# A change to a kernel

A Trainium2 kernel in raw Bass for eight cores. Each change is traced through the code before it is run; then its result is given, and at the end why.

## The inputs

From the reference program:

~~~python
D_MODEL = 2048
BATCH = 2
SEQ = 8192
DEPTH = 1
D_MIX = D_MODEL
HEAD_DIM = 128
D_A = D_MIX // 2
D_B = D_MIX - D_A
N_HEADS_A = D_A // HEAD_DIM
CHUNK = 128
CONV_W = 3
D_FF = 5632
D_IN = 2 * D_A + 3 * D_B
LN_EPS = 1e-5
ALPHA = float((2 * DEPTH) ** 0.25)
BETA = float((8 * DEPTH) ** -0.25)
def setup_inputs(seed: int = 0) -> dict:
    key = jax.random.key(seed)
    ks = jax.random.split(key, 24)
    f32 = jnp.float32
    n = lambda k, shape, s: jax.random.normal(k, shape, f32) * s
    L = DEPTH
    return {
        "x": jax.random.normal(ks[0], (BATCH, SEQ, D_MODEL), f32),
        "ffa_gate": n(ks[1], (L, D_MODEL, D_FF), D_MODEL ** -0.5),
        "ffa_up": n(ks[2], (L, D_MODEL, D_FF), D_MODEL ** -0.5),
        "ffa_down": n(ks[3], (L, D_FF, D_MODEL), BETA * D_FF ** -0.5),
        "ln_a_g": 1.0 + n(ks[4], (L, D_MODEL), 0.01),
        "ln_a_b": n(ks[5], (L, D_MODEL), 0.01),
        "w_in": n(ks[6], (L, D_MODEL, D_IN), D_MODEL ** -0.5),
        "b_in": n(ks[7], (L, D_IN), 0.01),
        "w_s": n(ks[8], (L, N_HEADS_A, CHUNK, CHUNK), 0.5 * CHUNK ** -0.5),
        "b_s": 1.0 + n(ks[9], (L, N_HEADS_A, CHUNK), 0.01),
        "ln_v_g": 1.0 + n(ks[10], (L, D_A), 0.01),
        "ln_v_b": n(ks[11], (L, D_A), 0.01),
        "conv_w": n(ks[12], (L, CONV_W, D_B), CONV_W ** -0.5),
        "w_out": n(ks[13], (L, D_MIX, D_MODEL), BETA * D_MIX ** -0.5),
        "b_out": n(ks[14], (L, D_MODEL), 0.01),
        "ln_m_g": 1.0 + n(ks[15], (L, D_MODEL), 0.01),
        "ln_m_b": n(ks[16], (L, D_MODEL), 0.01),
        "ffc_gate": n(ks[17], (L, D_MODEL, D_FF), D_MODEL ** -0.5),
        "ffc_up": n(ks[18], (L, D_MODEL, D_FF), D_MODEL ** -0.5),
        "ffc_down": n(ks[19], (L, D_FF, D_MODEL), BETA * D_FF ** -0.5),
        "ln_c_g": 1.0 + n(ks[20], (L, D_MODEL), 0.01),
        "ln_c_b": n(ks[21], (L, D_MODEL), 0.01),
    }
~~~

## The kernel

This version passes the check below. Parts that the changes do not touch are left out, as marked.

~~~python
import numpy as np
import concourse.bass as bass
import concourse.mybir as mybir
from concourse.bass_utils import run_bass_kernel_spmd
F32 = mybir.dt.float32
BF16 = mybir.dt.bfloat16
AF = mybir.ActivationFunctionType
ALU = mybir.AluOpType
ALPHA = float(2.0 ** 0.25)
LN_EPS = 1e-5
D, F, SEQ, BATCH, NCORES = 2048, 5632, 8192, 2, 8
DA = D // 2
DB = D - DA
NH = DA // 128
NG = DB // 128
DIN = 2 * DA + 3 * DB
KD = D // 128
NTOK = BATCH * SEQ // NCORES
NP = 2
TP = NTOK // NP
HALO = 2
C0 = 8
W = C0 + TP
TWO = ((C0, 512), (C0 + 512, 512))
THREE = tuple((C0 - HALO + 342 * i, 342) for i in range(3))
assert 3 * 342 == TP + HALO
GROUPS = (2, 3, 3, 3)
FIRST = (0, 2, 5, 8)
LASTG = len(GROUPS) - 1
RING = 49152
NSEM = 6
LAG = 2
NPAIR = KD // 2
LNAT = (3, 4, 6, 7, 9, 10, 12, 13)
SKEW = (("g", 0, 0), ("u", 0, 0), ("g", 1, 0), ("g", 0, 1), ("u", 0, 1), ("g", 1, 1), ("u", 1, 0), ("u", 1, 1))
OCG = ((0, 1, 2, 3), (1, 2, 3, 0))
COLS = {}
NCC = 0
for _nm, _n in (("lnag", KD), ("lnmg", KD), ("lnab", KD), ("lnmb", KD), ("lncg", KD), ("lncb", KD), ("bout", KD),
                ("bu", NH), ("bB", NG), ("bC", NG), ("bX", NG), ("cw", 3 * NG), ("gv", NH), ("bv", NH), ("hm", 1)):
    COLS[_nm] = NCC
    NCC += _n
HID = 12 * W * 2
WORK = HID + 4 * 3 * 342 * 4
Y0, U0 = 0, 8 * TP * 2
VG0 = U0 + 4 * 512 * 4
NB0 = VG0 + 4 * 512 * 4
H0 = 16 * TP * 2
assert NB0 + 4 * 512 * 2 <= WORK and H0 + 2 * W * 4 <= WORK and 2 * 4096 >= 2 * TP * 4
def subs(P, w):
    return THREE if (P, w) == (0, "a") else TWO
class Prog:
    def __init__(self, seen):
        self.seen = seen
        self.table, self.count, self.owner = {}, {}, {}
        nc = self.nc = bass.Bass("TRN2", target_bir_lowering=False)
        dt = lambda n, s: nc.dram_tensor(n, s, F32, kind="ExternalInput")
# ... lines 58 to 67 left out
        self.outT = nc.dram_tensor("outT", [D, NTOK], F32, kind="ExternalOutput")
        sb = nc.alloc_sbuf_tensor
        self.res = sb("res", [128, KD, W], F32)
        self.act = sb("act", [128, KD, W], BF16)
        self.work = sb("work", [128, WORK // 2], BF16)
        self.ring = sb("ring", [128, RING // 2], BF16)
        self.rbsq = sb("rbsq", [128, 2, 4, 512], BF16)
        self.rs = sb("rs", [128, 512], F32)
        self.cpp = sb("cppsb", [128, NCC], F32)
        self.cpa = sb("cpasb", [128, 4 * KD], F32)
        self.k2 = sb("k2", [128, NH, 128], F32)
        self.wT = sb("wTbf", [128, NH * 128], BF16)
        self.vrow = sb("vrow", [128, DA], BF16)
        self.ones_m = sb("ones_m", [128, 128], BF16)
        self.ones_1 = sb("ones_1", [128, 128], BF16)
        self.st = sb("vstat", [128, 16, 6], F32)
        self.sm = sb("vsmall", [128, 8, 16], F32)
        self.carry = sb("carry", [128, NG, 2], F32)
        self.ps = [nc.alloc_psum_tensor(f"ps{i}", [128, 512], F32) for i in range(8)]
        flat = self.res[:].rearrange("p k n -> p (k n)")
        self.wst = flat[:, 0:NH * 128]
        self.ones_f = flat[:, 1024:1152]
        self.brow = [flat[0:1, 2048 + 1024 * i:3072 + 1024 * i] for i in range(3)]
        self.bmid = flat[0:1, 6144:6656].bitcast(BF16)
        self.blow = flat[0:1, 6656:7168].bitcast(BF16)
        sem = nc.alloc_semaphore
        self.s_acc = sem("acc_done")
        self.s_act = sem("act_done")
        self.s_dve = sem("dve_done")
        self.s_mask = sem("mask_done")
        self.s_sum = sem("pair_sums_done")
        self.s_pan = [sem(f"panel{i}_loaded") for i in range(NSEM)]
        self.s_x = {(P, si): sem(f"x{P}{si}_act_loaded") for P in range(NP) for si in range(len(subs(P, "a")))}
        self.s_xres = {(P, si): sem(f"x{P}{si}_res_loaded") for P in range(NP) for si in range(len(subs(P, "a")))}
        self.s_out = {(P, s): sem(f"out{P}{s}_stored") for P in range(NP) for s in range(2)}
        self.s_cpp = sem("cols_loaded")
        self.s_bvin = sem("bvin_loaded")
        self.s_bs = sem("bs_loaded")
        self.s_ws = sem("ws_loaded")
        self.s_vrow = sem("vrow_placed")
        self.panels = []
        self.panel_no = {}
        self.lay_panels()
        self.nbank = 0
        self.nstat = 0
        self.freed = {}
        self.bank_of = {}
        self.slot_of = {}
        self.pend = []
        self.ngroup = 0
    def mark(self, sem, *names):
        n = self.count[sem] = self.count.get(sem, 0) + 1
        for nm in names:
            assert self.owner.setdefault(nm, sem) == sem, nm
            self.table[nm] = n
        return 1
    def at(self, *name):
        return self.seen[name] if self.seen else 1
    def hid(self, k, c, n):
        return self.work[:, k * W + c:k * W + c + n]
    def wf(self, off, n):
        return self.work[:, off // 2:off // 2 + 2 * n].bitcast(F32)
    def sg(self, si, mm, n):
        return self.wf(HID + 4 * n * (4 * si + mm), n)
    def y(self, slot, c, n):
        o = Y0 // 2 + slot * TP + c - C0
        return self.work[:, o:o + n]
    def u(self, hh):
        return self.wf(U0 + 2048 * hh, 512)
    def vg(self, tc):
        return self.wf(VG0 + 2048 * tc, 512)
    def nb(self, tc):
        return self.work[:, NB0 // 2 + 512 * tc:NB0 // 2 + 512 * (tc + 1)]
    def hrow(self, g):
        return self.wf(H0 + 4 * W * (g % 2), W)
    def conv(self, g):
        flat = self.rbsq[:].rearrange("p s c n -> p (s c n)")
        return flat[:, 2 * TP * (g % 2):2 * TP * (g % 2 + 1)].bitcast(F32)
    def col(self, name, i=0):
        o = COLS[name] + i
        return self.cpp[:, o:o + 1]
# ... lines 149 to 155 left out
        before = [i for i, p in enumerate(self.panels) if p["last"] and p["lo"] < hi and lo < p["hi"]]
# ... lines 157 to 164 left out
        for P in range(NP):
# ... lines 166 to 182 left out
                    self.add_panel((P, "X", half), win[:, b + 2 * DB:b + 2 * DB + 256], KD, 256)
                    self.add_panel((P, "B", half), win[:, b:b + 256], KD, 256)
                for key, cg in ((0, 0), (1, 1), (2, 2), (3, 3), (4, 0)):
                    self.add_panel((P, "O", key), wo[:, cg * 512:(cg + 1) * 512], KD, 512)
    def x_cols(self, P, c, n):
        o = HALO + P * TP + c - C0
        return self.xT.ap()[:, o:o + n].rearrange("(k p) n -> p k n", p=128)
    def sp(self):
        sp = self.nc.sync
        sp.dma_start(out=self.cpp[:], in_=self.cpp_d.ap()).then_inc(self.s_cpp, 16)
        sp.dma_start(out=self.brow[0], in_=self.bvin_d.ap()).then_inc(self.s_bvin, 16)
        sp.dma_start(out=self.wst, in_=self.wsT_d.ap()).then_inc(self.s_ws, 16)
        sp.dma_start(out=self.k2[:].rearrange("p h t -> p (h t)"), in_=self.bs_d.ap().partition_broadcast(128)).then_inc(self.s_bs, 16)
        sp.wait_ge(self.s_dve, self.at("bias_low"))
        sp.dma_start(out=self.vrow[1:2, :], in_=self.bmid).then_inc(self.s_vrow, 16)
        sp.dma_start(out=self.vrow[2:3, :], in_=self.blow).then_inc(self.s_vrow, 16)
        sp.wait_ge(self.s_vrow, 32)
        sp.wait_ge(self.s_dve, self.at("wT"))
        sp.wait_ge(self.s_acc, self.at("rw", 1))
        for si, (c, n) in enumerate(THREE):
            sp.dma_start(out=self.res[:, :, c:c + n], in_=self.x_cols(0, c, n)).then_inc(self.s_xres[0, si], 16)
        for P in range(NP):
            for s, (c, n) in enumerate(TWO):
                for q in range(4):
                    sp.wait_ge(self.s_act, self.at("ln_out", P, "c", s, 4 * q + 3))
                    o = P * TP + c - C0
                    dst = self.outT.ap()[512 * q:512 * (q + 1), o:o + n].rearrange("(k p) n -> p k n", p=128)
                    sp.dma_start(out=dst, in_=self.res[:, 4 * q:4 * q + 4, c:c + n]).then_inc(self.s_out[P, s], 16)
                if P + 1 < NP:
                    sp.wait_ge(self.s_out[P, s], 64)
                    sp.dma_start(out=self.res[:, :, c:c + n], in_=self.x_cols(P + 1, c, n)).then_inc(self.s_xres[P + 1, s], 16)
        for s in range(2):
            sp.wait_ge(self.s_out[NP - 1, s], 64)
    def pool_x(self, P, si):
        c, n = subs(P, "a")[si]
        self.nc.gpsimd.dma_start(out=self.act[:, :, c:c + n], in_=self.x_cols(P, c, n)).then_inc(self.s_x[P, si], 16)
    def pool(self):
        pool = self.nc.gpsimd
        self.pool_x(0, 0)
        for n, p in enumerate(self.panels):
            self.pool_sums(max([self.at("panel_used", i) for i in p["before"]], default=0))
            for i in p["before"]:
                pool.wait_ge(self.s_acc, self.at("panel_used", i))
            pool.dma_start(out=p["view"], in_=p["src"].rearrange("(k p) n -> p k n", p=128)).then_inc(self.s_pan[n % NSEM], 16)
            if n == 1:
                self.pool_x(0, 1)
                self.pool_x(0, 2)
                pool.wait_ge(self.s_ws, 16)
                for h in range(NH):
                    v = self.wst[:, h * 128:(h + 1) * 128]
                    pool.affine_select(out=v, in_=v, pattern=[[1, 128]], compare_op=ALU.is_ge, fill=0.0, base=0,
                                       channel_multiplier=-1).then_inc(self.s_mask, 1)
            if p["key"][1:] == ("c", "d", LASTG, 3) and p["key"][0] + 1 < NP:
                P = p["key"][0] + 1
                pool.wait_ge(self.s_acc, self.at("up", P - 1, "c", 10, 1, 3))
                self.pool_x(P, 0)
                self.pool_x(P, 1)
        self.pool_sums(None)
    def pool_sums(self, used):
        while self.sums:
            P, w, si, q = self.sums[0]
            if used is not None and self.at(*self.made(P, w, si, 2 * q + 1)[0]) > used:
                return
            self.sums.pop(0)
            self.pool_sum(P, w, si, q)
    def made(self, P, w, si, pos):
        if w == "m":
            cc = self.out_order(si)[pos][1]
            return ("out_ps", P, si, cc), ("w_out", P, si, cc), cc
        return ("down_ps", P, w, LASTG, si, pos), ("down", P, w, LASTG, si, pos), pos
    def pool_sum(self, P, w, si, q):
        pool = self.nc.gpsimd
        c, n = subs(P, w)[si]
        ca = self.made(P, w, si, 2 * q)[2]
        slot = (self.sum_no[P, w, si, q]) % 2
        before = self.slot_before[P, w, si, q]
        if before:
            pool.wait_ge(self.s_acc, self.at("sumsq", *before))
        pool.wait_ge(self.s_dve, self.at(*self.made(P, w, si, 2 * q + 1)[1]))
        pool.tensor_tensor(out=self.rbsq[:, slot, 2, 0:n], in0=self.res[:, ca, c:c + n], in1=self.res[:, ca + 1, c:c + n],
                           op=ALU.add).then_inc(self.s_sum, self.mark("sum", ("added", P, w, si, q)))
        pool.wait_ge(self.s_act, self.at("squared", P, w, si, 2 * q + 1))
        pool.tensor_tensor(out=self.rbsq[:, slot, 3, 0:n], in0=self.rbsq[:, slot, 0, 0:n], in1=self.rbsq[:, slot, 1, 0:n],
                           op=ALU.add).then_inc(self.s_sum, self.mark("sum", ("squares_added", P, w, si, q)))
    def take_bank(self, name, sem, *evicted):
        b = self.nbank % 4
        self.nbank += 1
        before = self.freed.get(b)
        self.freed[b] = (sem,) + evicted
        self.bank_of[name] = b
        return self.ps[b], before
    def pe_panel(self, key, first):
        n = self.panel_no[key]
        if first:
            self.nc.tensor.wait_ge(self.s_pan[n % NSEM], 16 * (n // NSEM + 1))
        return n, self.panels[n]["view"]
    def pe(self):
        pe = self.nc.tensor
        pe.wait_ge(self.s_dve, self.at("ones"))
        for P in range(NP):
            self.pe_ffn(P, "a")
            self.pe_mixer(P)
            self.pe_ffn(P, "c")
        self.pe_stat(0)
    def pe_stat(self, keep=LAG):
        pe = self.nc.tensor
        while self.pend and self.pend[0][-1] + keep <= self.ngroup:
# ... lines 290 to 301 left out
            pe.matmul(self.ps[b][:, 0:n], self.ones_m[:], self.rbsq[:, slot, 2, 0:n], start=(q == 0),
                      stop=(q == NPAIR - 1)).then_inc(self.s_acc, self.mark("acc", ("sum", P, w, si, q)))
            pe.wait_ge(self.s_sum, self.at("squares_added", P, w, si, q))
            pe.matmul(self.ps[b + 1][:, 0:n], self.ones_m[:], self.rbsq[:, slot, 3, 0:n], start=(q == 0),
                      stop=(q == NPAIR - 1)).then_inc(self.s_acc, self.mark("acc", ("sumsq", P, w, si, q)))
    def pe_gate_up(self, P, w, kind, j, si):
        pe = self.nc.tensor
        c, n = subs(P, w)[si]
        pn, view = self.pe_panel((P, w, kind, j), si == 0)
        for mm in range(4):
# ... lines 312 to 322 left out
            for k in range(KD):
                if fresh and w == "c":
                    pe.wait_ge(self.s_act, self.at("ln_out", P, "m", si, k))
                i = pe.matmul(ps[:, 0:n], view[:, k, mm * 128:(mm + 1) * 128], self.act[:, k, c:c + n],
                              start=(k == 0), stop=(k == KD - 1))
            i.then_inc(self.s_acc, self.mark("acc", name, ("panel_used", pn)))
            self.pe_stat(0)
    def pe_down(self, P, w, g, cg, si):
# ... lines 331 to 334 left out
        for c4 in range(4):
# ... lines 336 to 340 left out
            for k in range(kk):
                if cc == 0:
                    pe.wait_ge(self.s_dve, self.at("hid", P, w, FIRST[g] + k // 4, si, k % 4))
                i = pe.matmul(ps[:, 0:n], view[:, k, c4 * 128:(c4 + 1) * 128], self.hid(k, c, n), start=(k == 0), stop=(k == kk - 1))
            i.then_inc(self.s_acc, self.mark("acc", name, ("panel_used", pn)))
            self.ngroup += 1
            self.pe_stat()
# ... lines 348 to 375 left out
    def pe_rowsums(self):
        pe = self.nc.tensor
        pe.wait_ge(self.s_mask, NH)
        for i in range(2):
            pe.matmul(self.ps[4 + i][:, 0:512], self.ones_f, self.wst[:, i * 512:(i + 1) * 512], start=True,
                      stop=True).then_inc(self.s_acc, self.mark("acc", ("rw", i)))
            self.freed[4 + i] = (self.s_dve, "k2", 4 * i + 3)
    def pe_mix(self, P, p, s):
        pe = self.nc.tensor
        pe.wait_ge(self.s_dve, self.at("v_norm", P, p, s, 3))
        for hh in range(4):
            h = 4 * p + hh
            pe.wait_ge(self.freed[4 + hh][0], self.at(*self.freed[4 + hh][1:]))
            for tc in range(4):
                i = pe.matmul(self.ps[4 + hh][:, tc * 128:(tc + 1) * 128], self.nb(tc)[:, hh * 128:(hh + 1) * 128],
                              self.wT[:, h * 128:(h + 1) * 128], start=True, stop=True)
            i.then_inc(self.s_acc, self.mark("acc", ("mix", P, p, s, hh)))
            self.freed[4 + hh] = (self.s_dve, "y_mix", P, p, s, hh)
    def pe_mixer(self, P):
        pe = self.nc.tensor
        last = None
        for p, s in ((0, 0), (0, 1), (1, 0), (1, 1)):
            c, n = TWO[s]
            pn, view = self.pe_panel((P, "U", p), s == 0)
            for hh in range(4):
# ... lines 401 to 404 left out
                for k in range(KD):
                    if p == 0 and hh == 0:
                        pe.wait_ge(self.s_act, self.at("ln_out", P, "a", s + 1 if P == 0 else s, k))
                    i = pe.matmul(ps[:, 0:n], view[:, k, hh * 128:(hh + 1) * 128], self.act[:, k, c:c + n],
                                  start=(k == 0), stop=(k == KD - 1))
                i.then_inc(self.s_acc, self.mark("acc", name, ("panel_used", pn)))
                self.pe_stat(0)
                if hh == 1 and last:
# ... lines 413 to 416 left out
            for tc in range(4):
# ... lines 418 to 429 left out
                pe.matmul(ps[:, 0:512], self.ones_1[:], self.vrow[:, p * 512:(p + 1) * 512], start=False,
                          stop=True).then_inc(self.s_acc, self.mark("acc", ("v_ps", P, p, s, tc), ("panel_used", pn)))
            last = (p, s)
        for half in range(4):
            for jq in range(2):
                g = 2 * half + jq
                for kind in ("C", "X"):
                    pn, view = self.pe_panel((P, kind, half), jq == 0)
                    for si, (c, n) in enumerate(subs(P, "a")):
# ... lines 439 to 445 left out
                        for k in range(KD):
                            i = pe.matmul(ps[:, 0:n], view[:, k, jq * 128:(jq + 1) * 128], self.act[:, k, c:c + n],
                                          start=(k == 0), stop=(k == KD - 1))
                        i.then_inc(self.s_acc, self.mark("acc", name, ("panel_used", pn)))
                    if last:
                        self.pe_mix(P, *last)
                        last = None
            for jq in range(2):
                g = 2 * half + jq
                pn, view = self.pe_panel((P, "B", half), jq == 0)
                for s, (c, n) in enumerate(TWO):
# ... lines 457 to 460 left out
                    for k in range(KD):
                        i = pe.matmul(ps[:, 0:n], view[:, k, jq * 128:(jq + 1) * 128], self.act[:, k, c:c + n],
                                      start=(k == 0), stop=(k == KD - 1))
                    i.then_inc(self.s_acc, self.mark("acc", name, ("panel_used", pn)))
        for s in range(2):
            for pos, cc in self.out_order(s):
                self.pe_out(P, s, pos, cc)
    def out_order(self, s):
        return [(4 * i + c4, 4 * cg + c4) for i, cg in enumerate(OCG[s]) for c4 in range(4)]
    def pe_out(self, P, s, pos, cc):
        pe = self.nc.tensor
        c, n = TWO[s]
        c4 = cc % 4
        key = 4 if s == 1 and cc < 4 else cc // 4
        pn, view = self.pe_panel((P, "O", key), c4 == 0 and (s == 0 or key == 4))
        name = ("out_ps", P, s, cc)
        ps, before = self.take_bank(name, self.s_dve, "w_out", P, s, cc)
        if before:
            pe.wait_ge(before[0], self.at(*before[1:]))
        for k in range(KD):
            if pos == 0 and k < 8:
                pe.wait_ge(self.s_dve, self.at("y_a", P, k // 4, s, k % 4))
            elif pos == 0:
                pe.wait_ge(self.s_dve, self.at("y_b", P, k - 8, s))
            i = pe.matmul(ps[:, 0:n], view[:, k, c4 * 128:(c4 + 1) * 128], self.y(k, c, n), start=(k == 0), stop=(k == KD - 1))
        i.then_inc(self.s_acc, self.mark("acc", name, ("panel_used", pn)))
        self.ngroup += 1
        self.pe_stat()
        if pos % 2:
            self.pend.append((P, "m", s, n, pos // 2, self.ngroup))
    def amark(self, *name):
        return self.mark("act", name)
    def act_(self):
        act = self.nc.scalar
        act.wait_ge(self.s_dve, self.at("cols"))
        for P in range(NP):
            self.act_ffn(P, "a", (P - 1, "c", 1) if P else None)
            self.act_mixer(P, (P, "a", len(subs(P, "a")) - 1))
            self.act_ffn(P, "c", (P, "m", 1))
        self.act_ln_head(NP - 1, "c", 1)
        for q in range(KD // 2):
            self.act_ln(NP - 1, "c", 1, q)
    def act_stat(self, P, w, si, pos, cc, *made):
        act = self.nc.scalar
        c, n = subs(P, w)[si]
        slot = self.slot_of[P, w, si, pos // 2]
        act.wait_ge(self.s_dve, self.at(*made))
        before = self.slot_before[P, w, si, pos // 2]
        if before:
            act.wait_ge(self.s_sum, self.at("squares_added", *before))
        act.activation(out=self.rbsq[:, slot, pos % 2, 0:n], in_=self.res[:, cc, c:c + n], func=AF.Square).then_inc(
            self.s_act, self.amark("squared", P, w, si, pos))
    def act_ln_head(self, P, w, si):
        act = self.nc.scalar
        c, n = subs(P, w)[si]
        b = self.bank_of["stat", P, w, si]
        act.wait_ge(self.s_acc, self.at("sum", P, w, si, NPAIR - 1))
        if self.ln_before[P, w, si]:
            act.wait_ge(self.s_dve, self.at("ln_rstd", *self.ln_before[P, w, si]))
        act.activation(out=self.rs[:, 0:n], in_=self.ps[b][:, 0:n], func=AF.Square).then_inc(self.s_act, self.amark("ln_msq", P, w, si))
        act.wait_ge(self.s_dve, self.at("ln_var", P, w, si))
        act.activation(out=self.rs[:, 0:n], in_=self.rs[:, 0:n], func=AF.Sqrt).then_inc(self.s_act, self.amark("ln_std", P, w, si))
    def act_ln(self, P, w, si, q):
        act = self.nc.scalar
        c, n = subs(P, w)[si]
        for cc in (2 * q, 2 * q + 1):
            t = self.res[:, cc, c:c + n]
            out = t if w == "c" else self.act[:, cc, c:c + n]
            act.wait_ge(self.s_dve, self.at("ln_t", P, w, si, q))
            act.activation(out=out, in_=t, func=AF.Identity, bias=self.col(f"ln{w}b", cc),
                           scale=self.col(f"ln{w}g", cc)).then_inc(self.s_act, self.amark("ln_out", P, w, si, cc))
    def act_silu(self, P, w, j, si, mm):
        act = self.nc.scalar
        n = subs(P, w)[si][1]
        act.wait_ge(self.s_acc, self.at("gate", P, w, j, si, mm))
        if j:
            act.wait_ge(self.s_dve, self.at("hid", P, w, j - 1, si, mm))
        elif w == "c":
            act.wait_ge(self.s_dve, self.at("y_b", P, NG - 1, 1))
            act.wait_ge(self.s_act, self.at("c_row", P, NG - 1, len(subs(P, "a")) - 1))
        elif P:
            act.wait_ge(self.s_dve, self.at("hid", P - 1, "c", 10, 1, 3))
        act.activation(out=self.sg(si, mm, n), in_=self.ps[self.bank_of["gate", P, w, j, si, mm]][:, 0:n],
                       func=AF.Silu).then_inc(self.s_act, self.amark("silu", P, w, j, si, mm))
    def act_silus(self, P, w, j, si):
        for mm in range(4):
            self.act_silu(P, w, j, si, mm)
    def act_ffn(self, P, w, late):
        ns = len(subs(P, w))
        for g, npair in enumerate(GROUPS):
            for j in range(FIRST[g], FIRST[g] + npair):
                if g == 0 and ns == 2:
                    continue
                for si in range(ns):
                    self.act_silus(P, w, j, si)
            if g == 0 and ns == 2:
                self.act_silu(P, w, 0, 0, 0)
                self.act_ln_head(*late)
                for mm in range(1, 4):
                    self.act_silu(P, w, 0, 0, mm)
                for q in range(KD // 2):
                    self.act_ln(*late, q)
                self.act_silus(P, w, 1, 0)
                self.act_silus(P, w, 0, 1)
                self.act_silus(P, w, 1, 1)
        for si in range(ns):
            for cc in range(KD):
                self.act_stat(P, w, si, cc, cc, "down", P, w, LASTG, si, cc)
                if si:
                    self.act_beside(P, w, si - 1, cc)
    def act_beside(self, P, w, si, pos):
        if pos == 2:
            self.act_ln_head(P, w, si)
        if pos in LNAT:
            q = LNAT.index(pos)
            if q:
                self.act_ln(P, w, si, q - 1)
        if pos == KD - 1:
            self.act_ln(P, w, si, len(LNAT) - 1)
    def act_mixer(self, P, late):
        act = self.nc.scalar
        self.act_ln_head(*late)
        before = None
        for p, s in ((0, 0), (0, 1), (1, 0), (1, 1)):
            for hh in range(4):
                act.wait_ge(self.s_acc, self.at("u_ps", P, p, s, hh))
                if before:
                    act.wait_ge(self.s_dve, self.at("y_a", P, *before, hh))
                act.activation(out=self.u(hh), in_=self.ps[self.bank_of["u_ps", P, p, s, hh]][:, 0:512], func=AF.Gelu_apprx_tanh,
                               bias=self.col("bu", 4 * p + hh)).then_inc(self.s_act, self.amark("u", P, p, s, hh))
            for tc in range(4):
                if before is None:
                    self.act_ln(*late, 2 * tc)
                    self.act_ln(*late, 2 * tc + 1)
                act.wait_ge(self.s_acc, self.at("v_ps", P, p, s, tc))
                if before:
                    act.wait_ge(self.s_dve, self.at("y_a", P, *before, tc))
                act.activation(out=self.vg(tc), in_=self.ps[self.bank_of["v_ps", P, p, s, tc]][:, 0:512],
                               func=AF.Gelu_apprx_tanh).then_inc(self.s_act, self.amark("v", P, p, s, tc))
            act.wait_ge(self.s_dve, self.at("v_var", P, p, s))
            act.activation(out=self.sm[:, 5, :], in_=self.sm[:, 4, :], func=AF.Sqrt).then_inc(self.s_act, self.amark("v_std", P, p, s))
            before = (p, s)
        for g in range(NG):
            for si, (c, n) in enumerate(subs(P, "a")):
                act.wait_ge(self.s_acc, self.at("C", P, g, si))
                if g >= 2:
                    act.wait_ge(self.s_dve, self.at("tap2", P, g - 2))
                else:
                    act.wait_ge(self.s_dve, self.at("y_a", P, 1, 1, 3))
                act.activation(out=self.hrow(g)[:, c:c + n], in_=self.ps[self.bank_of["C", P, g, si]][:, 0:n], func=AF.Identity,
                               bias=self.col("bC", g)).then_inc(self.s_act, self.amark("c_row", P, g, si))
        for s in range(2):
            for pos, cc in self.out_order(s):
                self.act_stat(P, "m", s, pos, cc, "w_out", P, s, cc)
                if s:
                    self.act_beside(P, "m", 0, pos)
    def dmark(self, *name):
        return self.mark("dve", name)
    def dve(self):
        self.dve_setup()
        for P in range(NP):
            self.dve_ffn(P, "a", (P - 1, "c", 1) if P else None)
            self.dve_mixer(P, (P, "a", len(subs(P, "a")) - 1))
            self.dve_ffn(P, "c", (P, "m", 1))
        self.dve_ln_head(NP - 1, "c", 1)
        self.dve_ln_scale(NP - 1, "c", 1)
        for q in range(KD // 2):
            self.dve_ln(NP - 1, "c", 1, q)
    def dve_setup(self):
        dve = self.nc.vector
        dve.memset(self.ones_f, 1.0).then_inc(self.s_dve, self.dmark("ones_f"))
        dve.memset(self.vrow[:], 0.0).then_inc(self.s_dve, self.dmark("vrow0"))
        dve.memset(self.ones_1[:], 1.0).then_inc(self.s_dve, self.dmark("ones_1"))
        dve.memset(self.ones_m[:], 1.0 / D).then_inc(self.s_dve, self.dmark("ones"))
        dve.wait_ge(self.s_cpp, 16)
        dve.tensor_scalar(out=self.cpa[:], in0=self.cpp[:, 0:4 * KD], scalar1=ALPHA, scalar2=None,
                          op0=ALU.mult).then_inc(self.s_dve, self.dmark("scaled"))
        dve.wait_ge(self.s_dve, self.at("scaled"))
        dve.tensor_tensor(out=self.cpa[:, 2 * KD:3 * KD], in0=self.cpa[:, 2 * KD:3 * KD],
                          in1=self.cpp[:, COLS["bout"]:COLS["bout"] + KD], op=ALU.add).then_inc(self.s_dve, self.dmark("cols"))
        b0, b1, b2 = self.brow
        dve.wait_ge(self.s_bvin, 16)
        dve.wait_ge(self.s_dve, self.at("vrow0"))
        dve.tensor_copy(out=self.vrow[0:1, :], in_=b0).then_inc(self.s_dve, self.dmark("bias_hi"))
        dve.wait_ge(self.s_dve, self.at("bias_hi"))
        dve.tensor_tensor(out=b1, in0=b0, in1=self.vrow[0:1, :], op=ALU.subtract).then_inc(self.s_dve, self.dmark("bias_r1"))
        dve.wait_ge(self.s_dve, self.at("bias_r1"))
        dve.tensor_copy(out=self.bmid, in_=b1).then_inc(self.s_dve, self.dmark("bias_mid"))
        dve.wait_ge(self.s_dve, self.at("bias_mid"))
        dve.tensor_tensor(out=b2, in0=b1, in1=self.bmid, op=ALU.subtract).then_inc(self.s_dve, self.dmark("bias_r2"))
        dve.wait_ge(self.s_dve, self.at("bias_r2"))
        dve.tensor_copy(out=self.blow, in_=b2).then_inc(self.s_dve, self.dmark("bias_low"))
        dve.wait_ge(self.s_mask, NH)
        dve.tensor_copy(out=self.wT[:], in_=self.wst).then_inc(self.s_dve, self.dmark("wT"))
    def dve_k2(self):
        dve = self.nc.vector
        dve.wait_ge(self.s_bs, 16)
        for h in range(NH):
            dve.wait_ge(self.s_acc, self.at("rw", h // 4))
            dve.scalar_tensor_tensor(out=self.k2[:, h, :], in0=self.ps[4 + h // 4][:, (h % 4) * 128:(h % 4 + 1) * 128],
                                     scalar=self.col("bv", h), in1=self.k2[:, h, :], op0=ALU.mult,
                                     op1=ALU.add).then_inc(self.s_dve, self.dmark("k2", h))
    def dve_ln_head(self, P, w, si):
        dve = self.nc.vector
        c, n = subs(P, w)[si]
        b = self.bank_of["stat", P, w, si]
        dve.wait_ge(self.s_acc, self.at("sumsq", P, w, si, NPAIR - 1))
        dve.wait_ge(self.s_act, self.at("ln_msq", P, w, si))
        dve.scalar_tensor_tensor(out=self.rs[:, 0:n], in0=self.ps[b + 1][:, 0:n], scalar=LN_EPS, in1=self.rs[:, 0:n], op0=ALU.add,
                                 op1=ALU.subtract).then_inc(self.s_dve, self.dmark("ln_var", P, w, si))
    def dve_ln_scale(self, P, w, si):
        dve = self.nc.vector
        n = subs(P, w)[si][1]
        b = self.bank_of["stat", P, w, si]
        dve.wait_ge(self.s_act, self.at("ln_std", P, w, si))
        dve.wait_ge(self.s_dve, self.at("ln_var", P, w, si))
        dve.reciprocal(out=self.ps[b + 1][:, 0:n], in_=self.rs[:, 0:n]).then_inc(self.s_dve, self.dmark("ln_rstd", P, w, si))
        dve.wait_ge(self.s_dve, self.at("ln_rstd", P, w, si))
    def dve_ln(self, P, w, si, q):
        dve = self.nc.vector
        c, n = subs(P, w)[si]
        b = self.bank_of["stat", P, w, si]
        t = self.res[:, 2 * q:2 * q + 2, c:c + n]
        mean = self.ps[b][:, 0:n].unsqueeze(1).to_broadcast([128, 2, n])
        rstd = self.ps[b + 1][:, 0:n].unsqueeze(1).to_broadcast([128, 2, n])
        dve.wait_ge(self.s_act, self.at("squared", P, w, si, KD - 1))
        dve.wait_ge(self.s_sum, self.at("squares_added", P, w, si, NPAIR - 1))
        dve.tensor_tensor(out=t, in0=t, in1=mean, op=ALU.subtract).then_inc(self.s_dve, self.dmark("ln_cen", P, w, si, q))
        dve.wait_ge(self.s_dve, self.at("ln_cen", P, w, si, q))
        dve.tensor_tensor(out=t, in0=t, in1=rstd, op=ALU.mult).then_inc(self.s_dve, self.dmark("ln_t", P, w, si, q))
    def dve_beside(self, P, w, si, pos):
        if pos == 2:
            self.dve_ln_head(P, w, si)
        if pos == LNAT[0]:
            self.dve_ln_scale(P, w, si)
        if pos in LNAT:
            self.dve_ln(P, w, si, LNAT.index(pos))
    def dve_hid(self, P, w, j, si, mm):
        dve = self.nc.vector
        c, n = subs(P, w)[si]
        g = max(i for i in range(len(GROUPS)) if FIRST[i] <= j)
        k = 4 * (j - FIRST[g]) + mm
        dve.wait_ge(self.s_act, self.at("silu", P, w, j, si, mm))
        dve.wait_ge(self.s_acc, self.at("up", P, w, j, si, mm))
        dve.scalar_tensor_tensor(out=self.hid(k, c, n), in0=self.sg(si, mm, n), scalar=0.5,
                                 in1=self.ps[self.bank_of["up", P, w, j, si, mm]][:, 0:n], op0=ALU.mult,
                                 op1=ALU.mult).then_inc(self.s_dve, self.dmark("hid", P, w, j, si, mm))
    def dve_down(self, P, w, g, si, cc):
        dve = self.nc.vector
        c, n = subs(P, w)[si]
        t = self.res[:, cc, c:c + n]
        ps = self.ps[self.bank_of["down_ps", P, w, g, si, cc]][:, 0:n]
        dve.wait_ge(self.s_acc, self.at("down_ps", P, w, g, si, cc))
        if g:
            dve.wait_ge(self.s_dve, self.at("down", P, w, g - 1, si, cc))
            if w == "c" and g == 1:
                dve.scalar_tensor_tensor(out=t, in0=ps, scalar=self.cpa[:, 3 * KD + cc:3 * KD + cc + 1], in1=t, op0=ALU.add,
                                         op1=ALU.add).then_inc(self.s_dve, self.dmark("down", P, w, g, si, cc))
# ... lines 719 to 724 left out
        else:
            dve.wait_ge(self.s_act, self.at("ln_out", P, "m", si, cc))
            dve.wait_ge(self.s_dve, self.at("ln_t", P, "m", si, cc // 2))
            dve.scalar_tensor_tensor(out=t, in0=t, scalar=self.cpa[:, KD + cc:KD + cc + 1], in1=ps, op0=ALU.mult,
                                     op1=ALU.add).then_inc(self.s_dve, self.dmark("down", P, w, g, si, cc))
    def dve_hids(self, P, w, j, si):
        for mm in range(4):
            self.dve_hid(P, w, j, si, mm)
    def dve_ffn(self, P, w, late):
        ns = len(subs(P, w))
        for g, npair in enumerate(GROUPS):
            for j in range(FIRST[g], FIRST[g] + npair):
                if g == 0 and ns == 2:
                    continue
                for si in range(ns):
                    self.dve_hids(P, w, j, si)
                if (P, w, j) == (0, "a", 0):
                    self.dve_k2()
            if g == 0 and ns == 2:
                self.dve_ln_head(*late)
                self.dve_ln_scale(*late)
                for q in range(2):
                    self.dve_ln(*late, q)
                for mm in range(4):
                    self.dve_ln(*late, 2 + mm)
                    self.dve_hid(P, w, 0, 0, mm)
                for q in range(6, KD // 2):
                    self.dve_ln(*late, q)
                self.dve_hids(P, w, 0, 1)
                self.dve_hids(P, w, 1, 0)
                self.dve_hids(P, w, 1, 1)
            if g != LASTG:
                for cg in range(4):
                    for si in range(ns):
                        for c4 in range(4):
                            self.dve_down(P, w, g, si, 4 * cg + c4)
                continue
            for si in range(ns):
                for cc in range(KD):
                    self.dve_down(P, w, g, si, cc)
                    if si:
                        self.dve_beside(P, w, si - 1, cc)
    def dve_mixer(self, P, late):
# ... lines 768 to 775 left out
        for half in range(4):
            for g in (2 * half, 2 * half + 1):
                self.dve_conv(P, g)
            for g in (2 * half, 2 * half + 1):
                for s, (c, n) in enumerate(TWO):
                    dve.wait_ge(self.s_acc, self.at("B", P, g, s))
                    dve.wait_ge(self.s_dve, self.at("tap2", P, g))
                    dve.scalar_tensor_tensor(out=self.y(8 + g, c, n), in0=self.ps[self.bank_of["B", P, g, s]][:, 0:n],
                                             scalar=self.col("bB", g), in1=self.conv(g)[:, c - C0:c - C0 + n], op0=ALU.add,
                                             op1=ALU.mult).then_inc(self.s_dve, self.dmark("y_b", P, g, s))
                self.dve_residual(P, 2 * g)
                self.dve_residual(P, 2 * g + 1)
# ... lines 788 to 792 left out
    def dve_residual(self, P, cc):
        dve = self.nc.vector
        t = self.res[:, cc, C0:W]
        li = len(subs(P, "a")) - 1
        dve.wait_ge(self.s_act, self.at("ln_out", P, "a", li, cc))
        dve.wait_ge(self.s_dve, self.at("ln_t", P, "a", li, cc // 2))
        dve.tensor_scalar(out=t, in0=t, scalar1=self.cpa[:, cc:cc + 1], scalar2=self.cpa[:, 2 * KD + cc:2 * KD + cc + 1], op0=ALU.mult,
                          op1=ALU.add).then_inc(self.s_dve, self.dmark("residual", P, cc))
    def dve_vnorm(self, P, p, s):
# ... lines 802 to 804 left out
        for tc in range(4):
            dve.wait_ge(self.s_act, self.at("v", P, p, s, tc))
            for hh in range(4):
                dve.bn_stats(out=st[:, 4 * tc + hh, :], in_=self.vg(tc)[:, hh * 128:(hh + 1) * 128]).then_inc(
                    self.s_dve, self.dmark("v_bn", P, p, s, tc, hh))
        dve.wait_ge(self.s_dve, self.at("v_bn", P, p, s, 3, 3))
        dve.tensor_tensor(out=sm[:, 0, :], in0=st[:, :, 1], in1=st[:, :, 4], op=ALU.add).then_inc(self.s_dve, self.dmark("v_sum", *key))
        dve.tensor_tensor(out=sm[:, 1, :], in0=st[:, :, 1], in1=st[:, :, 4], op=ALU.subtract).then_inc(self.s_dve, self.dmark("v_dif", *key))
        dve.tensor_tensor(out=sm[:, 2, :], in0=st[:, :, 2], in1=st[:, :, 5], op=ALU.add).then_inc(self.s_dve, self.dmark("v_sq", *key))
        dve.wait_ge(self.s_dve, self.at("v_dif", *key))
        dve.tensor_tensor(out=sm[:, 3, :], in0=sm[:, 1, :], in1=sm[:, 1, :], op=ALU.mult).then_inc(self.s_dve, self.dmark("v_dif2", *key))
        dve.wait_ge(self.s_dve, self.at("v_sq", *key))
        dve.tensor_scalar(out=sm[:, 2, :], in0=sm[:, 2, :], scalar1=1.0 / 128, scalar2=LN_EPS, op0=ALU.mult,
                          op1=ALU.add).then_inc(self.s_dve, self.dmark("v_within", *key))
        dve.tensor_scalar(out=sm[:, 0, :], in0=sm[:, 0, :], scalar1=0.5, scalar2=None,
                          op0=ALU.mult).then_inc(self.s_dve, self.dmark("v_mean", *key))
        dve.wait_ge(self.s_dve, self.at("v_within", *key))
        dve.scalar_tensor_tensor(out=sm[:, 4, :], in0=sm[:, 3, :], scalar=0.25, in1=sm[:, 2, :], op0=ALU.mult,
                                 op1=ALU.add).then_inc(self.s_dve, self.dmark("v_var", *key))
        dve.wait_ge(self.s_act, self.at("v_std", *key))
        dve.reciprocal(out=sm[:, 6, :], in_=sm[:, 5, :]).then_inc(self.s_dve, self.dmark("v_rstd", *key))
        dve.wait_ge(self.s_dve, self.at("v_rstd", *key))
        for tc in range(4):
            for hh in range(4):
                i = 4 * tc + hh
                hs = slice(hh * 128, (hh + 1) * 128)
                dve.tensor_scalar(out=self.nb(tc)[:, hs], in0=self.vg(tc)[:, hs], scalar1=sm[:, 0, i:i + 1], scalar2=sm[:, 6, i:i + 1],
                                  op0=ALU.subtract, op1=ALU.mult).then_inc(self.s_dve, self.dmark("v_norm", P, p, s, tc))
    def dve_ya(self, P, p, s):
        dve = self.nc.vector
        c, n = TWO[s]
        for hh in range(4):
# ... lines 837 to 839 left out
            m3 = self.ps[4 + hh][:, 0:512].rearrange("p (c t) -> p c t", c=4)
            dve.wait_ge(self.s_acc, self.at("mix", P, p, s, hh))
            if hh == 0:
                dve.wait_ge(self.s_dve, self.at("v_norm", P, p, s, 3))
# ... lines 844 to 846 left out
            dve.wait_ge(self.s_dve, self.at("y_mix", P, p, s, hh))
            dve.wait_ge(self.s_act, self.at("u", P, p, s, hh))
            dve.tensor_tensor(out=self.y(h, c, n), in0=self.vg(hh), in1=self.u(hh), op=ALU.mult).then_inc(
                self.s_dve, self.dmark("y_a", P, p, s, hh))
    def dve_conv(self, P, g):
# ... lines 852 to 854 left out
        if P:
            dve.wait_ge(self.s_dve, self.at("tap2", P, g - 2) if g >= 2 else self.at("y_a", P, 1, 1, 3))
            dve.tensor_copy(out=hr[:, C0 - 2:C0], in_=self.carry[:, g, :]).then_inc(self.s_dve, self.dmark("h_head", P, g))
        for si, (c, n) in enumerate(cs):
            dve.wait_ge(self.s_acc, self.at("X", P, g, si))
            dve.wait_ge(self.s_act, self.at("c_row", P, g, si))
            dve.scalar_tensor_tensor(out=hr[:, c:c + n], in0=self.ps[self.bank_of["X", P, g, si]][:, 0:n], scalar=self.col("bX", g),
                                     in1=hr[:, c:c + n], op0=ALU.add, op1=ALU.mult).then_inc(self.s_dve, self.dmark("h_prod", P, g, si))
        if P == 0:
            dve.wait_ge(self.s_dve, self.at("h_prod", P, g, 0))
            dve.tensor_scalar(out=hr[:, C0 - 2:C0], in0=hr[:, C0 - 2:C0], scalar1=self.col("hm"), scalar2=None,
                              op0=ALU.mult).then_inc(self.s_dve, self.dmark("h_head", P, g))
        dve.wait_ge(self.s_dve, self.at("h_head", P, g))
        dve.wait_ge(self.s_dve, self.at("h_prod", P, g, len(cs) - 1))
        if P == 0:
            dve.tensor_copy(out=self.carry[:, g, :], in_=hr[:, W - 2:W]).then_inc(self.s_dve, self.dmark("carry", g))
        if g >= 2:
            dve.wait_ge(self.s_dve, self.at("y_b", P, g - 2, 1))
        dve.tensor_scalar(out=cv, in0=hr[:, C0 - 2:W - 2], scalar1=self.col("cw", g), scalar2=None,
                          op0=ALU.mult).then_inc(self.s_dve, self.dmark("tap0", P, g))
        dve.wait_ge(self.s_dve, self.at("tap0", P, g))
        dve.scalar_tensor_tensor(out=cv, in0=hr[:, C0 - 1:W - 1], scalar=self.col("cw", NG + g), in1=cv, op0=ALU.mult,
# ... lines 877 to 880 left out
    def dve_out(self, P, s, cc):
        dve = self.nc.vector
        c, n = TWO[s]
        t = self.res[:, cc, c:c + n]
        dve.wait_ge(self.s_acc, self.at("out_ps", P, s, cc))
        dve.wait_ge(self.s_dve, self.at("residual", P, cc))
        dve.tensor_tensor(out=t, in0=self.ps[self.bank_of["out_ps", P, s, cc]][:, 0:n], in1=t,
                          op=ALU.add).then_inc(self.s_dve, self.dmark("w_out", P, s, cc))
    def note_order(self):
        order = [(P, w, si) for P in range(NP) for w in ("a", "m", "c") for si in range(len(subs(P, w)))]
        self.ln_before = dict(zip(order, [None] + order[:-1]))
        seq = [o + (q,) for o in order for q in range(NPAIR)]
        self.slot_before = {q: seq[i - 2] if i >= 2 else None for i, q in enumerate(seq)}
        self.sums = list(seq)
        self.sum_no = {q: i for i, q in enumerate(seq)}
    def write(self):
        self.note_order()
        self.sp()
        self.pool()
        self.pe()
        self.act_()
        self.dve()
        return self
def build():
    counted = Prog(None).write()
    return Prog(counted.table).write().nc
# ... lines 907 to 932 left out
def kernel(**inputs):
    nc = build()
    in_maps = [host_inputs(inputs, core) for core in range(NCORES)]
    res = run_bass_kernel_spmd(nc, in_maps, core_ids=list(range(NCORES)))
    out = np.empty((BATCH * SEQ, D), np.float32)
    for core in range(NCORES):
        out[core * NTOK:(core + 1) * NTOK] = res.results[core]["outT"].T
    return out.reshape(BATCH, SEQ, D)
~~~

## The check

Each version is built for the chip and then run in the instruction-level simulator with its race detector on. The run must end, and the outputs must be finite and agree with the reference within bounds. A version can fail by a data race, a semaphore race, a deadlock, NaN or inf, wrong values, a read of memory that it has not written, or a refusal by the build. The simulator fills memory that was never written with NaN and refuses most reads of bytes that still belong to an earlier tile.

## Change 1, to the kernel above

~~~diff
--- before.py
+++ after.py
@@ -30,6 +30,7 @@
 RING = 49152
 NSEM = 6
 LAG = 2
+POOLQ = (5, 6, 7)
 NPAIR = KD // 2
 LNAT = (3, 4, 6, 7, 9, 10, 12, 13)
 SKEW = (("g", 0, 0), ("u", 0, 0), ("g", 1, 0), ("g", 0, 1), ("u", 0, 1), ("g", 1, 1), ("u", 1, 0), ("u", 1, 1))
@@ -96,6 +97,9 @@
         self.s_dve = sem("dve_done")
         self.s_mask = sem("mask_done")
         self.s_sum = sem("pair_sums_done")
+        self.s_tail = sem("last_chunks_normalised")
+        stat = self.rbsq[:].rearrange("p s c n -> p (s c n)")
+        self.tail = [stat[:, 1024 * i:1024 * (i + 1)].bitcast(F32) for i in range(2)]
         self.s_pan = [sem(f"panel{i}_loaded") for i in range(NSEM)]
         self.s_x = {(P, si): sem(f"x{P}{si}_act_loaded") for P in range(NP) for si in range(len(subs(P, "a")))}
         self.s_xres = {(P, si): sem(f"x{P}{si}_res_loaded") for P in range(NP) for si in range(len(subs(P, "a")))}
@@ -238,6 +242,19 @@
                 self.pool_x(P, 0)
                 self.pool_x(P, 1)
         self.pool_sums(None)
+        self.pool_tail()
+    def pool_tail(self):
+        pool = self.nc.gpsimd
+        c, n = TWO[1]
+        pool.wait_ge(self.s_act, self.at("tail_scale"))
+        for q in POOLQ:
+            for cc in (2 * q, 2 * q + 1):
+                t = self.res[:, cc, c:c + n]
+                pool.tensor_tensor(out=t, in0=t, in1=self.tail[0], op=ALU.subtract).then_inc(
+                    self.s_tail, self.mark("tail", ("tail_cen", cc)))
+                pool.wait_ge(self.s_tail, self.at("tail_cen", cc))
+                pool.tensor_tensor(out=t, in0=t, in1=self.tail[1], op=ALU.mult).then_inc(
+                    self.s_tail, self.mark("tail", ("tail_t", cc)))
     def pool_sums(self, used):
         while self.sums:
             P, w, si, q = self.sums[0]
@@ -497,9 +514,22 @@
             self.act_ffn(P, "a", (P - 1, "c", 1) if P else None)
             self.act_mixer(P, (P, "a", len(subs(P, "a")) - 1))
             self.act_ffn(P, "c", (P, "m", 1))
-        self.act_ln_head(NP - 1, "c", 1)
-        for q in range(KD // 2):
-            self.act_ln(NP - 1, "c", 1, q)
+        self.act_tail()
+    def act_tail(self):
+        act = self.nc.scalar
+        P, w, si = NP - 1, "c", 1
+        b = self.bank_of["stat", P, w, si]
+        act.wait_ge(self.s_acc, self.at("sumsq", P, w, si, NPAIR - 1))
+        self.act_ln_head(P, w, si)
+        act.activation(out=self.tail[0], in_=self.ps[b][:, 0:512], func=AF.Copy).then_inc(self.s_act, self.amark("tail_mean"))
+        act.wait_ge(self.s_dve, self.at("ln_rstd", P, w, si))
+        act.activation(out=self.tail[1], in_=self.ps[b + 1][:, 0:512], func=AF.Copy).then_inc(self.s_act, self.amark("tail_scale"))
+        own = [q for q in range(KD // 2) if q not in POOLQ]
+        for i, q in enumerate(own):
+            self.act_ln(P, w, si, q)
+            if i < len(POOLQ) and i >= 1:
+                self.act_ln(P, w, si, POOLQ[i - 1])
+        self.act_ln(P, w, si, POOLQ[-1])
     def act_stat(self, P, w, si, pos, cc, *made):
         act = self.nc.scalar
         c, n = subs(P, w)[si]
@@ -526,7 +556,10 @@
         for cc in (2 * q, 2 * q + 1):
             t = self.res[:, cc, c:c + n]
             out = t if w == "c" else self.act[:, cc, c:c + n]
-            act.wait_ge(self.s_dve, self.at("ln_t", P, w, si, q))
+            if (P, w, si) == (NP - 1, "c", 1) and q in POOLQ:
+                act.wait_ge(self.s_tail, self.at("tail_t", cc))
+            else:
+                act.wait_ge(self.s_dve, self.at("ln_t", P, w, si, q))
             act.activation(out=out, in_=t, func=AF.Identity, bias=self.col(f"ln{w}b", cc),
                            scale=self.col(f"ln{w}g", cc)).then_inc(self.s_act, self.amark("ln_out", P, w, si, cc))
     def act_silu(self, P, w, j, si, mm):
@@ -624,7 +657,7 @@
             self.dve_ffn(P, "c", (P, "m", 1))
         self.dve_ln_head(NP - 1, "c", 1)
         self.dve_ln_scale(NP - 1, "c", 1)
-        for q in range(KD // 2):
+        for q in range(KD // 2 - len(POOLQ)):
             self.dve_ln(NP - 1, "c", 1, q)
     def dve_setup(self):
         dve = self.nc.vector
~~~

### Trace

1. The hunks, in order.
 - `POOLQ = (5, 6, 7)` is a new constant: the pairs covering chunks 10 to 15.
 - `__init__` gains the semaphore `s_tail` and `self.tail`, two F32 views over `rbsq`. No SBUF is added.
 - `pool()` gains `pool_tail`: six chunks of `res`, columns `TWO[1]`, are centred and scaled on GpSimd.
 - `act_()` replaces the final head and loop with `act_tail`: two PSUM copies into `tail`, then `act_ln` in a new pair order.
 - `act_ln` waits on `s_tail` for the POOLQ pairs of (1, "c", 1).
 - The final `dve_ln` loop in `dve()` shrinks from 8 pairs to `range(5)`.
 - `sp()` is unchanged.

2. Bytes of the tail views. `rbsq` is [128, 2, 4, 512] bf16, which is 4096 elements per partition. `tail[0]` is elements 0 to 1023: slot 0, planes 0 and 1 (the squares). `tail[1]` is elements 1024 to 2047: slot 0, planes 2 and 3 (the pair sums). Each view is 512 F32 elements, which matches n = 512 in `TWO[1]`. The bitcast has the same form as the one in `conv`.

3. Can a late statistics access still use slot 0? The order list holds 3+2+2+2+2+2 = 13 blocks of 8 pairs, so sums are numbered 0 to 103. The last, 103, uses slot 1, and 102 uses slot 0. `act_tail` first runs `act.wait_ge(self.s_acc, self.at("sumsq", P, w, si, NPAIR - 1))`, the last matmul of pair 103. PE matmuls complete in program order per the Trainium skill's TensorE page, so the reads of slot 0 for pair 102 have ended. The GpSimd writes and reads of pair 102 ended earlier, because PE waited for `squares_added` before its matmul. ACT's squares ended before those additions. Slot 0 is free at that point, and this suspicion falls.

4. Are `tail` bytes written before GpSimd reads them? ACT writes `tail[0]` (mark `tail_mean`), then waits for `ln_rstd`, then writes `tail[1]` (mark `tail_scale`). `pool.wait_ge(self.s_act, self.at("tail_scale"))` covers both, since both marks count on `s_act` and ACT is a strict FIFO. The first GpSimd subtraction then reads the mean, and the multiplication reads the reciprocal deviation, each from the right view.

5. GpSimd on `res`. For cc = 10 the subtraction increments `s_tail` to 1, the wait is for 1, and the multiplication raises it to 2. For cc = 12 the values are 5 and 6, and for cc = 15 they are 11 and 12. The in-place read after write is therefore held by a semaphore. All operands are SBUF F32 tensors of [128, 512], so no PSUM operand reaches GpSimd. Earlier readers of chunks 10 to 15 are the squaring activations and the pair additions; step 3's chain has them finished before `tail_scale`. DVE's last `down` writes precede those squares by `act.wait_ge(self.s_dve, self.at(*made))`.

6. Does DVE still touch those chunks? `range(KD // 2 - len(POOLQ))` is 0 to 4, chunks 0 to 9. There is no overlap, and `ln_t` for pairs 5 to 7 is no longer waited for, because the `act_ln` branch selects `tail_t` there. Earlier phases keep the original wait, since the condition names only (1, "c", 1).

7. PSUM banks of the tail. ACT's first Copy reads bank b after issuing the square root. DVE needs only `ln_std`, writes bank b+1 with the reciprocal, then reads bank b as the mean in `dve_ln`. No wait in `dve_ln_scale` or `dve_ln` names `tail_mean`, so an ACT read and a DVE read of bank b are unordered. The second Copy reads bank b+1 after `ln_rstd`, and DVE's multiplication by `rstd` reads the same bank, also unordered. The Trainium skill's PSUM page says that two engines reading one bank and quadrant at once raise a collision. Whether they overlap depends on timing, and whether the detector counts two reads is not shown. This stays a possible fault.

8. ACT's new pair order. `own` is [0, 1, 2, 3, 4]. At i = 0 it runs pair 0. At i = 1 it runs pair 1, then `POOLQ[0]` = 5. At i = 2 it runs pair 2, then 6. At i = 3 it runs pair 3, at i = 4 pair 4, and the last line runs 7. All eight pairs occur once. The chunk order is 0, 1, 2, 3, 10, 11, 4, 5, 12, 13, 6, 7, 8, 9, 14, 15.

9. Who depends on that order? SP stores `res` in four groups of four chunks: `sp.wait_ge(self.s_act, self.at("ln_out", P, "c", s, 4 * q + 3))`. Let B be the `s_act` count before the first `ln_out` of the tail. The marks are: chunk 3 at B+4, chunk 11 at B+6, chunk 7 at B+12, chunk 8 at B+13, chunk 9 at B+14, chunk 15 at B+16.
 - q = 0 waits for B+4: chunks 0 to 3 are done.
 - q = 1 waits for B+12: chunks 4 to 7 are done.
 - q = 2 waits for chunk 11's mark, B+6, which the previous wait has already passed. The DMA then reads chunks 8 to 11.
 - q = 3 waits for B+16, the end.

10. Is q = 2 closed by anything else? Chunks 8 and 9 are written by `act_ln` for pair 4 at B+13 and B+14, while SP has observed only B+12. DVE's pair 4 writes `ln_cen` and `ln_t` are waited for by ACT only just before chunk 8, so SP is not ordered behind them either. The store's own lines are `sp.dma_start(out=dst, in_=self.res[:, 4 * q:4 * q + 4, c:c + n])` after that one wait, with no wait on `s_dve`. In the old order 0 to 15, the mark of chunk 11 came after 8 and 9, so one wait covered four chunks; the interleaving removes this. The store of chunks 8 to 11 is unordered with ACT's in-place writes of 8 and 9, whatever the timing.

11. Remaining places. ACT's `act_ln` of pair 5 waits for `tail_t` of 10 and 11, and GpSimd depends only on `tail_scale`, issued earlier, so no cycle arises. DVE waits for `ln_msq` and `ln_std`, both issued by `act_ln_head`. `s_tail` is incremented by GpSimd alone. The omitted parts of `pe_stat` hide the stat bank choice, which does not affect step 10.

12. Weighing. The bank reads of step 7 are a possible conflict. The store of step 9 is unordered on every schedule: a DRAM store reads `res` chunks 8 and 9 while ACT may be writing them. The stored values could also be wrong, but the race detector should meet the unordered pair first. The forecast is a data race at the last tile's third store.

Verdict before the run: it fails with a data race (chance of passing: 3 in 100).

### Result

The version failed with a data race.

~~~text
PsumBankConflict: PSUM bank conflict (core 0): DVE READ(ps4) and the earlier Activation READ(ps4) both use PSUM bank 4, partitions 0-31, and nothing orders them: the earlier instruction is Activation instruction #935 and engine DVE is only synchronized with Activation instructions through #934.
Prior Instruction I-29488 : ACT Activation out=[dt.float32@rbsq_set:[[2048, 128], [1, 512]]] in=[dt.float32@ps4_set:[[512, 128], [1, 512]], 0, 1, 0] func=ActivationFunctionType.Copy  update:S[act_done]++1
Current Instruction I-34358 : DVE TensorTensor out=[dt.float32@res_set+520:[[16512, 128], [1032, 2], [1, 512]]] in=[dt.float32@res_set+520:[[16512, 128], [1032, 2], [1, 512]], dt.float32@ps4_set:[[512, 128], [0, 2], [1, 512]]] op=AluOpType.subtract  update:S[dve_done]++1
~~~

## Trying a fix

Step 7 found it: Activation #935 is the `tail_mean` Copy of ps4, and DVE, synchronized through #934 (`ln_std`), subtracts ps4 in `dve_ln`. One wait for `tail_scale` orders ps4 and the bank b+1 twin. Step 10's third store needs the largest of its four marks.

~~~diff
--- before.py
+++ after.py
@@ -209,5 +209,5 @@
             for s, (c, n) in enumerate(TWO):
                 for q in range(4):
-                    sp.wait_ge(self.s_act, self.at("ln_out", P, "c", s, 4 * q + 3))
+                    sp.wait_ge(self.s_act, max(self.at("ln_out", P, "c", s, 4 * q + i) for i in range(4)))
                     o = P * TP + c - C0
                     dst = self.outT.ap()[512 * q:512 * (q + 1), o:o + n].rearrange("(k p) n -> p k n", p=128)
@@ -658,4 +658,5 @@
         self.dve_ln_head(NP - 1, "c", 1)
         self.dve_ln_scale(NP - 1, "c", 1)
+        self.nc.vector.wait_ge(self.s_act, self.at("tail_scale"))
         for q in range(KD // 2 - len(POOLQ)):
             self.dve_ln(NP - 1, "c", 1, q)
~~~

Both Copies complete before DVE's first subtraction. ACT needs only `ln_rstd` for `tail_scale`, and DVE issues that before the new wait, so no cycle arises. The third store now waits for B+14, which covers chunks 8 to 11; the other stores keep their counts. No semaphore or memory is added. What remains is a fault hidden behind the first one, most likely in the reuse of `rbsq` or the `s_tail` waits, and both look ordered. Chance of passing: 92 in 100.

The patched version passed the check.

The pass confirms that, with both waits in place, the detector finds no unordered pair; the patched version was not run on a chip. The patch cures the bank fault, with slightly more order than needed: DVE's first subtraction needs only `tail_mean`, so its overlap with the second Copy is given up. The store wait closes step 10's fault by code, but no run tested that hunk alone. The GpSimd share of the tail stays.

## Why change 1 failed

The deciding rule comes from the Trainium skill's PSUM page: no two engines may access one bank and quadrant at once, two reads included. The message shows that the checker applies it.

In the passing kernel ACT read bank b in the final tail only for `ln_msq`, which `dve_ln_head` waited for, and never read bank b + 1 there. The Copies added reads that no DVE wait covered.

On a chip an overlap raises the collision error with mostly wrong reads, by the same page; whether these two overlap there is not run.

The trace in hindsight. The verdict, a data race, was right. The forecast place and the ranking were not: step 12 put the third store first, while the reported pair is the one step 7 found.

Step 7, "This stays a possible fault": no wait orders the pair on any schedule. Its doubt about two reads is settled: the message counts READ against READ.

Step 12, "the race detector should meet the unordered pair first", meaning the store: the bank conflict was reported instead.

Steps 8 to 10 recount correctly. That store race is real by code, but no run reported it.

To carry over. When a change adds a ScalarE read of a PSUM bank and quadrant that VectorE also accesses, look for waits that order the two accesses, directly or through a chain, because two reads collide too. When it reorders completions, recheck each consumer that waits on one item's count to cover several.
